# Two-layer hybrid model with retention, gated recurrence, differential attention and feed-forward

A Trainium2 kernel in Tile, and a series of changes to it. Each change is traced through the code, then its result is given.

The kernel first traces its instructions into `_Plan`, which records dependencies by tile and span in `add` and `_span`, and adds explicit edges through `queue`, `in_turn`, `behind` and `order`. A list scheduler then picks one order under the buffer counts of each tag, and `issue` emits the instructions in that order. Weights stream through `wraw`, `whi` and `wlo` tiles, and each main product is three TensorE matmuls on high and low parts, accumulated in the `main` PSUM tiles, or for `final` in `acc` and `bank` tiles. Retention, gated recurrence and differential attention run as side groups between these products, using `slot` tiles, `bank` and `acc` PSUM banks, and the `tp` temporaries. `values` evacuates a value product into a `vsrc` tile, and `to_tokens` turns it token-major into `vt` for the heads to read.

## The inputs

The reference program's inputs, by name, type and shape:

~~~text
x: float32 [1, 256, 1024]
meta: float32 [16, 1024]
norm_mix_g: float32 [2, 1024]
w_in: float32 [2, 1024, 13312]
w_branch: float32 [2, 3, 1024, 1024]
w_out: float32 [2, 1024, 1024]
hg_lb: float32 [2, 1024]
da_lambda: float32 [2, 4, 64]
da_subln_g: float32 [2, 128]
norm_ffn_g: float32 [2, 1024]
w_ffn_in: float32 [2, 1024, 5632]
ffn_conv_w: float32 [2, 3, 5632]
ffn_conv_b: float32 [2, 5632]
w_ffn_out: float32 [2, 2816, 1024]
norm_final_g: float32 [1024]
~~~

## The kernel

This version passes the check below. Parts that the changes do not touch are left out, as marked.

~~~python
import bisect
import heapq
import math
from contextlib import ExitStack
import numpy as np
import concourse.bass as bass
import concourse.tile as tile
from concourse import mybir
from concourse.bass_isa import ReduceOp
F32 = mybir.dt.float32
F32R = mybir.dt.float32r
U8 = mybir.dt.uint8
AF = mybir.ActivationFunctionType
ALU = mybir.AluOpType
PSUM = bass.MemoryType.PSUM
ADD, SUB, MUL = ALU.add, ALU.subtract, ALU.mult
P = 128
DEPTH = 2
META = 16
SEQ = 256
T = META + SEQ
D = 1024
KD = D // P
FF = 2816
FK = FF // P
EPS = 1e-6
THETA = 10000.0
RET_HEADS, RET_DK = 4, 128
DA_DH = 64
MASKED = -1e30
LEVELS = (64, 32, 16, 8, 4, 2, 1)
TAIL = T - 2 * P
BANK = 512
CHUNK_TILES = 8
SLOTS = 14
LEAD = 6.0
MARGIN = 12.0
EARLY = 12.0
DEFER = 4
WARM = 11
MARKS = "+!*"
LATE = 3
HOLD, PULL = 3.0, 8.0
BACK = 0.09
SURE = 0.3
BASE = {"rq": 0, "rk": 4, "rv": 8, "rg": 16, "hq": 24, "hf": 32, "hi": 40, "hg": 48,
        "dq": 56, "dk": 64, "dv": 72, "m0": 80, "m1": 88, "m2": 96}
def _pairs(name, lo, hi):
    return [(name, j) for j in range(lo, hi)]
ORDER = (
    _pairs("hq", 0, 2) + _pairs("hf", 0, 4) + _pairs("hg", 0, 4) + _pairs("hi", 0, 2)
    + [("+hga", 0), ("!hga", 0), ("+hgoa", 0)]
    + _pairs("hq", 2, 4)
    + [("+hgb", 0)]
    + _pairs("rg", 0, 4) + _pairs("rq", 0, 2) + _pairs("rk", 0, 2) + _pairs("hi", 2, 4)
    + _pairs("rv", 0, 4)
    + [("!hgoa", 0), ("+ret", 0)]
    + _pairs("dq", 0, 2) + _pairs("m0", 0, 4)
    + [("!hgb", 0)]
    + _pairs("dv", 0, 2)
    + [("+hgob", 0)]
    + _pairs("dk", 0, 2)
    + [("+daa", 0), ("*b0", 0), ("!ret", 0), ("!hgob", 0)]
    + _pairs("dq", 2, 4) + _pairs("b0", 0, 4) + _pairs("dk", 2, 4) + _pairs("dv", 2, 4)
    + [("+dab", 0)]
# ... lines 66 to 72 left out
def _ktiles(name):
    return FK if name == "fo" else KD
def _ks(name):
    ks = list(range(_ktiles(name)))
    if name in BASE or name == "fi":
        return ks
    blocks = [ks[i : i + 4][::-1] for i in range(0, len(ks), 4)]
    if name == "wo":
        blocks[-1] = [5, 4, 7, 6]
    return sum(blocks, [])
def _turns(li):
# ... lines 84 to 87 left out
    if li == 0:
        groups[:2] = [pairs[:2]]
    turned = [[x] for n in (BASE, ("fi",)) for x in [x for x in pairs if x[0] in n][DEFER - 1 : DEFER]]
    out = []
    for group in groups:
        if group == [("fo", 3)]:
            out.append([("fo", 3, k, f) for f in range(2) for k in _ks("fo")])
        else:
# ... lines 96 to 98 left out
            out[-1] += [x + (k, f) for x in group for k in ks[nk // 2 :] for f in range(2)]
            if group in turned:
                out[-1] = out[-1][nk:] + out[-1][:nk]
    if li == DEPTH - 1:
        out.append([("fo", j, k, f) for k in range(FK) for j in range(KD // 2) for f in range(2)])
    return out
STREAM = sum(2 * _ktiles(n) for n, _ in ORDER if n[0] not in MARKS)
LINE = 256
BEGIN = 64
BLOCK = 64
WIDE = 320
ROOM = CHUNK_TILES * P + LINE // 4
T0 = META - 2
FULL = ("rk", "rv", "hf", "hi", "dk", "dv")
APART = (64, 160)
# ... lines 114 to 164 left out
def _rope_perm(d):
    out = []
    for q in range(d // 32):
        out += list(range(16 * q, 16 * q + 16))
        out += list(range(d // 2 + 16 * q, d // 2 + 16 * q + 16))
    return np.array(out)
def _columns(name, tile_):
    c = np.arange(tile_ * P, (tile_ + 1) * P)
    if name in ("rq", "rk"):
        return c[_rope_perm(128)]
    if name in ("dq", "dk"):
        p = _rope_perm(64)
        return c[np.concatenate([p, 64 + p])]
    return c
# ... lines 179 to 199 left out
def _rope_tables(d, reps):
    f = np.float32
    inv = f(THETA) ** (-np.arange(0, d, 2, dtype=f) / f(d))
    ang = np.arange(T, dtype=f)[None, :] * inv[:, None].astype(f)
    cos, sin = np.cos(ang).astype(f), np.sin(ang).astype(f)
    perm = _rope_perm(d)
    c = np.concatenate([cos, cos])[perm]
    s = np.concatenate([-sin, sin])[perm]
    return np.tile(c, (reps, 1)), np.tile(s, (reps, 1))
C_COS_R, C_SIN_R, C_COS_D, C_SIN_D, C_MASK, C_IDENT, C_OWN, C_DECT, C_FIRST, C_SUM, C_MAP, C_END = \
    np.cumsum([0, T, T, T, T, T, P, P, P, 4 * META, 4 * META, 2]).tolist()
def _constants():
# ... lines 212 to 216 left out
    c[:, C_MASK + T - P : C_MASK + T] = np.where(k[None, :] <= k[:, None], 0.0, MASKED)
    c[:, C_IDENT : C_IDENT + P] = np.eye(P, dtype=f)
    lg = np.log1p(-np.exp2(-5.0 - np.arange(RET_HEADS, dtype=f))).astype(f)
    def decay(keys, queries):
        gap = (queries[None, :] - keys[:, None]).astype(f)
        d = np.exp(lg[None, :, None] * np.maximum(gap, 0)[:, None, :]) * f(RET_DK ** -0.5)
        return np.where(gap[:, None, :] >= 0, d, 0).astype(f)
# ... lines 224 to 234 left out
    def level(s, keys, queries):
        q, key = np.arange(queries)[None, :], np.arange(keys)[:, None]
        return ((key // (2 * s) == q // s) & (key % (2 * s) < s)).astype(f)
    def odd(keys, queries):
        return (np.arange(keys)[:, None] == 2 * np.arange(queries)[None, :] + 1).astype(f)
    def even(keys, queries):
        return (np.arange(keys)[:, None] == np.arange(queries)[None, :] // 2 * 2).astype(f)
    lev = np.zeros((P, 2 * 64 + 192), f)
    block = [level(s, 32, 16) for s in LEVELS[2:6]] + [odd(32, 16), even(32, 32)]
    lev[:, :112] = np.tile(np.concatenate(block, axis=1), (4, 1))
    inner = [even(TAIL, 16), level(2, TAIL, 8), odd(TAIL, 8), level(4, TAIL, 8), level(8, TAIL, 8)]
    lev[:64, 2 * 64 :] = np.concatenate([np.kron(np.eye(4, dtype=f), x) for x in inner], axis=1)
    return c, dec, lev
S_GM, S_GF, S_LB, S_SUB, S_CW, S_CB, S_LAM, S_END = np.cumsum(
    [0, DEPTH * KD, DEPTH * KD, DEPTH * 8, DEPTH, DEPTH * 3 * 2 * FK, DEPTH * 2 * FK,
     DEPTH * 4 * DA_DH]).tolist()
def _small(norm_mix_g, norm_ffn_g, hg_lb, da_subln_g, ffn_conv_w, ffn_conv_b,
           da_lambda):
    def feat(a):
        a = a.reshape(-1, a.shape[-1] // P, P)
        return a.transpose(2, 0, 1).reshape(P, -1)
    parts = [feat(norm_mix_g), feat(norm_ffn_g), feat(hg_lb), feat(da_subln_g),
             feat(ffn_conv_w), feat(ffn_conv_b),
             np.broadcast_to(da_lambda.reshape(1, -1), (P, da_lambda.size))]
    return np.ascontiguousarray(np.concatenate(parts, axis=1))
def _layout(x, meta, norm_mix_g, w_in, w_branch, w_out, hg_lb, da_lambda, da_subln_g,
            norm_ffn_g, w_ffn_in, ffn_conv_w, ffn_conv_b, w_ffn_out, norm_final_g):
    h = np.concatenate([meta, x[0]], axis=0).T.reshape(KD, P, T).transpose(1, 0, 2)
    c, dec, lev = _constants()
    return {
        "h": np.ascontiguousarray(h).reshape(P, KD * T),
        "w": _stream(w_in, w_branch, w_out, w_ffn_in, w_ffn_out),
        "small": _small(norm_mix_g, norm_ffn_g, hg_lb, da_subln_g, ffn_conv_w,
                        ffn_conv_b, da_lambda),
        "const": c, "dec": dec, "lev": lev,
        "gl": np.ascontiguousarray(np.broadcast_to(norm_final_g.reshape(1, D), (P, D))),
    }
class _Op:
    __slots__ = ("engine", "run", "cost", "key", "func", "tiles", "need", "after", "ready", "fed")
    def __init__(self, engine, run, cost, key, func):
        self.engine, self.run, self.cost, self.key, self.func = engine, run, cost, key, func
        self.tiles, self.need, self.after, self.ready, self.fed = set(), 0, [], 0.0, 0.0
class _Plan:
    CROSS = 0.4
    FREE = 0.5
    SWITCH = 1.3
    SETS = {AF.Exp: "le", AF.Ln: "le", AF.Silu: "silu", AF.Sigmoid: "sigmoid"}
    def __init__(self, tc):
        self.tc, self.nc = tc, tc.nc
        self.ops, self.seen, self.tag, self.room = [], {}, {}, {}
        self.key = 0.0
        self.group = None
        self.psum = set()
        self.main = []
    def tile(self, pool, shape, dtype, tag, bufs, name):
        t = pool.tile(shape, dtype, tag=tag, name=name, bufs=bufs)
        n = t.tensor.name
        self.seen[n] = []
        if tag in ("main", "bank", "acc"):
            self.psum.add(n)
        self.tag[n] = tag
        self.room[tag] = bufs
        return t
    def _span(self, ap):
        step = ap.ap[0][0]
        lo = ap.offset % step
        hi = lo + 1 + sum((n - 1) * abs(s) for s, n in ap.ap[1:])
        if ap.tensor.name in self.psum:
            lo, hi = lo // BANK * BANK, -(-hi // BANK) * BANK
        return ap.tensor.name, lo, hi
    def add(self, engine, run, cost, outs, ins, func=None):
        op = _Op(engine, run, cost, self.key, func)
        deps = set()
        for aps, write in ((ins, False), (outs, True)):
            for ap in aps:
                n, lo, hi = self._span(ap)
                if n not in self.seen:
                    continue
                op.tiles.add(n)
                keep = []
                for e in self.seen[n]:
                    if e[0] < hi and lo < e[1] and (write or e[3]):
                        deps.add(e[2])
                        if write and lo <= e[0] and e[1] <= hi:
                            continue
                    keep.append(e)
                keep.append((lo, hi, op, write))
                self.seen[n] = keep
        deps.discard(op)
        op.need = len(deps)
        for d in deps:
            d.after.append(op)
        self.ops.append(op)
        if self.group is not None:
            self.group.append(op)
        return op
    def hold(self, *tiles):
        for t in tiles:
            self.ops[-1].tiles.add(t.tensor.name)
    def queue(self, first, last):
        first.need += 1
        last.after.append(first)
    def in_turn(self, ops):
        taken, last = {}, {}
        for op in ops:
            for n in sorted(op.tiles):
                tag = self.tag[n]
                if n in taken:
                    self.queue(op, taken[n])
                    continue
                taken[n] = op
                if last.get(tag, op) is not op:
                    self.queue(op, last[tag])
                last[tag] = op
    def spread(self, ops, a, b):
        total = sum(o.cost + 0.25 for o in ops)
        at = 0.0
        for o in ops:
            o.key = a + (b - a) * at / total
            at += o.cost + 0.25
    def order(self):
        times, mains = [m.key for m in self.main], set(self.main)
        for op in self.ops:
            i = bisect.bisect_right(times, op.key - EARLY) - 1
            if i >= 0 and op not in mains:
                self.queue(op, self.main[i])
        left = {}
        for op in self.ops:
            for n in op.tiles:
                left[n] = left.get(n, 0) + 1
# ... lines 365 to 372 left out
        def push(op):
            nonlocal count
            count += 1
            heapq.heappush(later[op.engine], (op.ready, count, op))
        for op in self.ops:
            if op.need == 0:
                push(op)
        def start(op, t):
            want = {}
            for n in op.tiles:
                if n not in held:
                    want[self.tag[n]] = want.get(self.tag[n], 0) + 1
            for tag, k in want.items():
                if len(free[tag]) < k:
                    return None
                t = max(t, sorted(free[tag])[k - 1])
            return t
        def rank(op, t):
            if op.engine == "pe" and op not in mains:
                return op.key - PULL if beside and op.fed + SURE <= t else op.key + HOLD
            late = 8.0 if op.func in self.SETS and self.SETS[op.func] != tables else 0.0
            return op.key + late
# ... lines 395 to 456 left out
    def issue(self):
        order = [None] + self.order()
        with self.tc.manual_schedule():
            for op in order:
                if op is None:
                    self.nc.scalar.preload_act_table_set("natural_log_exp_and_others")
                else:
                    op.run()
class _Engine:
    def __init__(self, plan, engine, name, fixed, each):
        self.plan, self.engine, self.name, self.fixed, self.each = plan, engine, name, fixed, each
# ... lines 468 to 495 left out
class _Weights:
    def __init__(self, plan, pool, w, act, dve, sp):
        self.plan, self.pool, self.w = plan, pool, w
        self.act, self.dve, self.sp = act, dve, sp
        self.used = 0
        self.places = _places()
    def part(self, t, at, two, one, outer, inner):
        return bass.AP(t.tensor, t.offset + at, [list(t.ap[0]), [max(two, 1), outer], [one, inner], [1, P]])
    def next(self):
        c, i = divmod(self.used, CHUNK_TILES)
        self.used += 1
        if i == 0:
            due = self.plan.key
            room = [P, ROOM]
            raw = self.plan.tile(self.pool, [P, CHUNK_TILES * P], F32, "wraw", 3, f"wraw{c}")
            hi = self.plan.tile(self.pool, room, F32R, "whi", 4, f"whi{c}")
            lo = self.plan.tile(self.pool, room, F32R, "wlo", 4, f"wlo{c}")
# ... lines 513 to 528 left out
    def chunk(self):
        for _ in range(CHUNK_TILES):
            self.next()
        return self.cut
def build(tc, a, depth=DEPTH, probe=None):
    with ExitStack() as ctx:
        plan = _Plan(tc)
        _trace(ctx, tc, plan, a, depth, probe or {})
        plan.issue()
    return plan
def _trace(ctx, tc, plan, a, depth, probe):
# ... lines 540 to 546 left out
    cp = ctx.enter_context(tc.tile_pool(name="cp", bufs=1))
    wp = ctx.enter_context(tc.tile_pool(name="wp", bufs=3))
    sp = ctx.enter_context(tc.tile_pool(name="sp", bufs=SLOTS))
    gp = ctx.enter_context(tc.tile_pool(name="gp", bufs=3))
    tp = ctx.enter_context(tc.tile_pool(name="tp", bufs=2))
    mp = ctx.enter_context(tc.tile_pool(name="mp", bufs=2, space=PSUM))
    bp = ctx.enter_context(tc.tile_pool(name="bp", bufs=2, space=PSUM))
    weights = _Weights(plan, wp, a["w"], act, dve, sync)
    serial = [0]
    def new(pool_, shape, dt, tag, bufs, name):
        serial[0] += 1
        return plan.tile(pool_, shape, dt, tag, bufs, f"{name}_{serial[0]}")
    def fixed(shape, name, dt=F32):
        return new(cp, shape, dt, name, 1, name)
    def slot(name, dt=F32):
        return new(sp, [P, 4 * T], dt, "slot", SLOTS, name)
    def slot4(name, dt=F32):
        return slot(name, dt).rearrange("p (a t) -> p a t", a=4)
    def gate_tile(name):
        return new(gp, [P, KD, T], F32, "gate", 3, name)
    def temp(cols, tag, bufs=2):
        return new(tp, [P, cols], F32, tag, bufs, tag)
    def temp2(tag, bufs=2):
        return temp(2 * T, tag, bufs).rearrange("p (a t) -> p a t", a=2)
    def bank(name):
        return new(bp, [P, 512], F32, "bank", 2, name)
    def acc_bank(name):
        return new(bp, [P, 512], F32, "acc", 2, name)
    def tt(out, x, y, op):
        dve.tensor_tensor(out=out, in0=x, in1=y, op=op)
    def stt(out, x, s, y, op0, op1):
        dve.scalar_tensor_tensor(out=out, in0=x, scalar=s, in1=y, op0=op0, op1=op1)
    def ts(out, x, s1, s2, op0, op1=ALU.bypass):
        dve.tensor_scalar(out=out, in0=x, scalar1=s1, scalar2=s2, op0=op0, op1=op1)
    def pair(t, n=2):
        return t.unsqueeze(1).to_broadcast([t.shape[0], n, t.shape[1]])
    def note(name, t):
        if name in probe:
            sync.dma_start(probe[name], t)
# ... lines 586 to 607 left out
    def ones(value, name):
        t = fixed([P, P], name)
        pool.memset(t, value)
        return t
# ... lines 612 to 622 left out
    def x_tile(k, folded):
        return tuple(t[:, k % 4, :] for t in xs[1 if k >= 4 else 2 if folded else 0])
# ... lines 625 to 627 left out
    def lambda_init(li):
        return 0.8 - 0.6 * math.exp(-0.3 * li)
# ... lines 630 to 656 left out
    def rsqrt(out, ms, scale=1.0):
        act.activation(out, ms, AF.Ln, bias=eps, scale=scale)
        act.activation(out, out, AF.Exp, scale=-0.5)
    class Norm:
        def __init__(self, g, first=0, adds=dve):
            self.g, self.first, self.adds = g, first, adds
            self.acc = temp2("sum", 1)[:, :, first:]
            self.rest = None
            self.folded = False
            self.pairs = 0
        def take(self, ks):
            for k in ks:
                hi, lo = x_tile(k, False)
                act.activation(hi, h[:, k, :], AF.Identity, scale=self.g[:, k : k + 1])
                stt(lo, h[:, k, :], self.g[:, k : k + 1], hi.bitcast(F32), MUL, SUB)
        def square(self, ks):
            x = h[:, ks[0] : ks[-1] + 1, self.first :]
            if ks[0] == 0:
                act.activation(self.acc, x, AF.Square)
                return
            sq = temp2("two_c", 1)[:, : len(ks), self.first :]
            act.activation(sq, x, AF.Square)
            if ks[-1] == KD - 1 and len(ks) == 1:
                self.rest = sq[:, 0, :]
            else:
                acc = self.acc[:, : len(ks), :]
                self.adds.tensor_tensor(out=acc, in0=acc, in1=sq, op=ADD)
        def mean(self):
            tt(self.acc[:, 0, :], self.acc[:, 0, :], self.acc[:, 1, :], ADD)
            self.ps = bank("ms")[:, self.first : T]
            pe.matmul(self.ps, ones_d, self.acc[:, 0, :], start=True, stop=self.rest is None)
        def finish(self):
            if self.rest is None:
                self.mean()
            else:
                pe.matmul(self.ps, ones_d, self.rest, start=False, stop=True)
            rsqrt(rstd[:, self.first :], self.ps)
        def next(self):
            self.pairs += 1
            if self.pairs != DEFER + 1:
                return
            self.folded = True
            ys = []
            for k in range(KD):
# ... lines 701 to 705 left out
                plan.key = clock[0] - 6.0 + 0.7 * k
                hi, lo = x_tile(k, True)
                act.activation(hi, y, AF.Identity, scale=self.g[:, k : k + 1])
                stt(lo, y, self.g[:, k : k + 1], hi.bitcast(F32), MUL, SUB)
    def le_set():
        silus = [op for op in plan.ops if op.func == AF.Silu]
        op = plan.add("act", None, 0.0, [], [], AF.Ln)
        for before in silus:
            plan.queue(op, before)
    clock = [0.0]
    ahead = []
    def products(xs, name, j, t0=0):
# ... lines 718 to 721 left out
        tiles = turns.pop(0)
        main = lambda: new(mp, [P, 2, 512], F32, "main", 2, "main")[:, :, t0:T]
        ps = {i: main() for i in sorted({x[1] for x in tiles})}
        to = {x: ps[x[0]][:, x[1], :] for x in {x[1::2] for x in tiles}}
# ... lines 726 to 735 left out
            def run(o=to[i, f], wh=wh, wl=wl, hi=hi, lo=lo, first=not begun, last=left[i, f] == 0):
                nc.tensor.matmul(o, wh, hi, start=first, stop=False)
                nc.tensor.matmul(o, wh, lo, start=False, stop=False)
                nc.tensor.matmul(o, wl, hi, start=False, stop=last)
            plan.main.append(plan.add("pe", run, cost, [to[i, f]], [wh, wl, hi, lo]))
            clock[0] += cost
        plan.key = clock[0] - 1.0
        if (name, j) == ("fo", 3):
            return [to[j, f] for f in range(2)]
        ahead.extend(ps[i] for i in ps if i != j)
        return ps[j]
    def evacuate(out, ps):
        factor = pair(rstd[:, T - ps.shape[2] :])
        if norm.folded:
            act.activation(out, ps, AF.Copy)
        elif norm.adds is pool and norm.pairs == 1:
            act.activation(out, ps, AF.Copy)
            plan.key += 2.0
            pool.tensor_tensor(out=out, in0=out, in1=factor, op=MUL)
        else:
            tt(out, ps, factor, MUL)
    def rotate(out, ps, table):
        t0 = T - ps.shape[2]
        sh = temp2("two_c", 1)[:, :, t0:]
        dve.stream_shuffle(sh, ps, mask=[(i + 16) % 32 for i in range(32)])
        tt(out, ps, pair(const[:, 2 * table * T + t0 : (2 * table + 1) * T]), MUL)
        tt(sh, sh, pair(const[:, (2 * table + 1) * T + t0 : (2 * table + 2) * T]), MUL)
        tt(out, out, sh, ADD)
    def split(hi, lo, x):
        act.activation(hi, x, AF.Copy)
        tt(lo, x, hi.bitcast(F32), SUB)
    def to_tokens(src, vt, e):
        pt = bank("vt").rearrange("p (f c e) -> p f c e", f=2, c=2)
        for f in range(2):
            for c in range(2):
                pe.transpose(pt[:, f, c, :], src[:, f, c * P : (c + 1) * P], ident)
        for f in range(2):
            act.activation(vt[:, :, e + f * P : e + (f + 1) * P], pt[:, f], AF.Copy)
    def tail_tokens(tails):
        pm = bank("vm")
        pe.transpose(pm[:, :P], tails, ident)
        vs = temp(P, "vs", 4)
        act.activation(vs, pm[:, :P], AF.Copy)
        return vs
    def inverse(r, sq, n):
        pool.partition_all_reduce(r, sq, P, ReduceOp.add)
        rsqrt(r, r, 1.0 / n)
    def split_blocks(name, blocks, t0):
        his, los = [], []
        for x in blocks:
            hi, lo = slot4(name + "hi", F32R), slot4(name + "lo", F32R)
            split(hi[:, :, t0:], lo[:, :, t0:], x[:, :, t0:])
            his.append(hi)
            los.append(lo)
        return lambda k: (his[k // 4][:, k % 4, :], los[k // 4][:, k % 4, :])
    for li in range(depth):
        last = li == depth - 1
        turns = _turns(li)
        t0 = T0 if last else 0
        if li == 0:
            norm = Norm(small[:, S_GM : S_GM + KD], adds=pool)
            for k in range(KD):
                plan.key = 1.4 * k - 4.0
                norm.take([k])
            for j in range(4):
                plan.key = 1.0 + 2.5 * j
                norm.square([2 * j, 2 * j + 1])
            norm.finish()
            plan.key = 45.0 + EARLY
            parameters()
        st = {}
        def ret_tail():
            q, k = (st[n][:, :, 2 * P :].unsqueeze(1).to_broadcast([P, 2, 4, TAIL]) for n in ("rq", "rk"))
            ks = temp(P, "tw")
            twice = lambda t: t.rearrange("p (e h t) -> p e h t", e=2, h=4)
            pool.tensor_copy(twice(ks), k)
            s1 = bank("s1")[:, :P]
            pe.matmul(twice(s1), ks, q, start=True, stop=True)
            w = temp(P, "tw")
            tt(w, s1, const[:, C_DECT : C_DECT + P], MUL)
            o = acc_bank("ro")[:, :P]
            pe.matmul(o, st["rvs"], w, start=True, stop=True)
            st["ro"] = temp(P, "tw")
            act.activation(st["ro"], o, AF.Copy)
        def ret_head(hd):
            q, k, vt, gate = st["rq"], st["rk"], st["rvt"], st["rg"]
            if hd == 0:
                st["dec"] = slot4("dec")
                sync.dma_start(st["dec"].rearrange("p h t -> p (h t)"), a["dec"])
            dec = st["dec"][:, hd, :]
            s1 = bank("s1")
            a1 = temp(T + P + TAIL, "wts")
            parts = ((0, t0, t0, dec[:, t0:]), (P, P, T, dec[:, : P + TAIL]))
            for k0, q0, at, _ in parts:
                pe.matmul(s1[:, at : at + T - q0], k[:, hd, k0 : k0 + P], q[:, hd, q0:], start=True, stop=True)
                plan.hold(a1)
            for _, q0, at, by in parts:
                tt(a1[:, at : at + T - q0], s1[:, at : at + T - q0], by, MUL)
            os = [acc_bank("ro") for _ in range(2)]
            sq = temp2("sum", 1)
            for e in range(2):
                o = os[e]
                ec = slice((hd * 2 + e) % 4 * P, (hd * 2 + e) % 4 * P + P)
                v = vt[(hd * 2 + e) // 4]
                pe.matmul(o[:, t0:T], v[:, 0, ec], a1[:, t0:T], start=True, stop=False)
                pe.matmul(o[:, P:T], v[:, 1, ec], a1[:, T : T + P + TAIL], start=False, stop=True)
            for e in range(2):
                i = (e * 4 + hd) * TAIL
                tt(os[e][:, 2 * P : T], os[e][:, 2 * P : T], st["ro"][:, i : i + TAIL], ADD)
            for e in range(2):
                act.activation(sq[:, e, t0:], os[e][:, t0:T], AF.Square)
            tt(sq[:, 0, t0:], sq[:, 0, t0:], sq[:, 1, t0:], ADD)
            r = temp(T, "hr")
            inverse(r[:, t0:], sq[:, 0, t0:], 2 * P)
            for e in range(2):
                g = gate[:, hd * 2 + e, t0:]
                y = temp(T, "ho")[:, t0:]
                tt(y, os[e][:, t0:T], r[:, t0:], MUL)
                tt(g, y, g, MUL)
        def hg_heads(b):
            hs = range(4)
            col = lambda t, hd: t[:, li, 4 * b + hd : 4 * b + hd + 1]
            k, q = st[f"hf{b}"], st[f"hq{b}"]
            total = st[f"he{b}"]
            for hd in hs:
                ts(total[:, hd, :], total[:, hd, :], col(keep, hd), col(floor, hd), MUL, ADD)
                ts(k[:, hd, :], k[:, hd, :], col(keep, hd), None, MUL)
            at = slot4("at")
            tail = slice(2 * P, T)
            kt = temp(4 * 4 * TAIL, "kt", 1).rearrange("p (l h t) -> p l h t", l=4, h=4)
            qt = temp(12 * TAIL, "qt", 1)
            qt1, qt2 = (qt[:, c : c + 64].rearrange("p (h t) -> p h t", h=4) for c in (0, 64))
            qt4, qt8 = (qt[:, c : c + 32].rearrange("p (h t) -> p h t", h=4) for c in (128, 160))
            am = temp(4 * TAIL, "am", 3)
            amh = am[:64].rearrange("p (h t) -> p h t", h=4)
            near = temp(8 * 32, "near", 1).rearrange("p (g t) -> p g t", g=8)
            pool.memset(at, 0.0)
            pool.memset(am, 0.0)
            pool.memset(near, 0.0)
            def halves(t, s, end=2 * P):
                return t[:, :, :end].rearrange("p h (n two s) -> p h n two s", two=2, s=s)
            def right(t, s):
                return halves(t, s, t.shape[2])[:, :, :, 1, :]
            def fill(out, mask, x):
                s = out.shape[3]
                mask = mask.rearrange("p (n s) -> p n s", s=s).unsqueeze(1).to_broadcast([P, 8, 16 // s, s])
                dve.copy_predicated(out, mask, x.rearrange("p g (n s) -> p g n s", s=s))
            def blocks(calls, out, *moving):
                def run():
                    for o, keys, x in calls:
                        nc.tensor.matmul(o, keys, x, start=True, stop=True)
                plan.add("pe", run, 0.02 * len(calls) + 0.3, [out], [k, *moving])
            def quarters(out, moving, x):
                return blocks([(out[32 * t : 32 * t + 32, 2 * hd + c], k[:, hd, c * P + 32 * t : c * P + 32 * t + 32], x(hd, c, t))
                               for hd in hs for c in range(2) for t in range(4)], out, moving)
            extra = slot("extra")
            odd = extra[:, : 8 * P].rearrange("p (h c t) -> p h c t", h=4, c=2)
            act.activation(qt2[:, :, 8:], right(q[:, :, tail], 1)[:, :, :, 0], AF.Copy)
            act.activation(odd[:, :, :, 64:], q[:, :, : 2 * P].rearrange("p h (c n two) -> p h c n two", c=2, two=2)[:, :, :, :, 1], AF.Copy)
            tt(right(q, 1), right(q, 1), right(total, 1), MUL)
            room, at0 = slot("tot"), 0
            for i, s in reversed(list(enumerate(LEVELS))):
                pl = bank("lev")
                wide = pl[:, :256].rearrange("p (g t) -> p g t", g=8)
                some = pl[:, :128].rearrange("p (g t) -> p g t", g=8)
                tokens = lambda c, t: slice(c * P + 32 * t, c * P + 32 * t + 32)
                if s == 1:
                    quarters(wide, q, lambda hd, c, t: q[:, hd, tokens(c, t)])
                    dve.copy_predicated(near, lev[:, 80:112].unsqueeze(1).to_broadcast([P, 8, 32]), wide)
                elif s == 2:
                    act.activation(odd[:, :, :, :64].rearrange("p h c (n s) -> p h c n s", s=2),
                                   q[:, :, : 2 * P].rearrange("p h (c n two s) -> p h c n two s", c=2, two=2, s=2)[:, :, :, :, 1, :], AF.Copy)
                    quarters(wide.rearrange("p g (two t) -> p g two t", two=2), odd,
                             lambda hd, c, t: odd[:, hd, c, :].rearrange("p (two t) -> p two t", two=2)[:, :, 16 * t : 16 * t + 16])
                    fill(right(near, 2), lev[:, 48:64], wide[:, :, :16])
                    fill(right(near, 1), lev[:, 64:80], wide[:, :, 16:])
                elif s < 32:
                    quarters(some.rearrange("p g (n s) -> p g n s", s=s), q, lambda hd, c, t: right(q[:, hd : hd + 1, tokens(c, t)], s)[:, 0])
                    fill(right(near, s), lev[:, 16 * (i - 2) : 16 * (i - 1)], some)
                elif s == 32:
                    for t in range(4):
                        here = slice(32 * t, 32 * t + 32)
                        act.activation(at[here, :, : 2 * P].rearrange("p h (c t) -> p h c t", c=2)[:, :, :, here],
                                       near[here].rearrange("p (h c) t -> p h c t", c=2), AF.Copy)
                    far = some.rearrange("p (h two) t -> p h (two t)", two=2)
                    blocks([(far[64 * n + 32 * c : 64 * n + 32 * c + 32, hd], k[:, hd, c * P + 64 * n : c * P + 64 * n + 32],
                             q[:, hd, c * P + 64 * n + 32 : c * P + 64 * n + 64]) for hd in hs for n in range(2) for c in range(2)], far, q)
                    for n in range(2):
                        for c in range(2):
                            x = far[64 * n + 32 * c : 64 * n + 32 * c + 32]
                            to = at[64 * n : 64 * n + 32, :, c * P + 64 * n + 32 : c * P + 64 * n + 64]
                            if c:
                                act.activation(to, x, AF.Copy)
                            else:
                                dve.tensor_copy(to, x)
# ... lines 931 to 1032 left out
        def da_head(b, hd):
# ... lines 1034 to 1042 left out
            def scores():
                for q0, nk, at in tiles:
                    for m in range(2):
                        half = slice(64 * m, 64 * m + 64)
                        nc.tensor.matmul(ss[m][:, at : at + nk], q[half, hd, q0 : q0 + P], k[half, hd, :nk], start=True, stop=True)
            plan.add("pe", scores, 0.95, [x[:, : T + P + META] for x in ss], [q[:, hd, :], k[:, hd, :]])
            plan.hold(*sb, a1)
# ... lines 1050 to 1066 left out
            w = sb[0]
            wt = bank("wt")
            def turn(wt=wt, w=w):
                for i, c in enumerate((0, P, T)):
                    nc.tensor.transpose(wt[:, i * P : (i + 1) * P], w[:, c : c + P], ident)
            plan.add("pe", turn, 0.33, [wt[:, : 3 * P]], [w[:, : T + P]])
            act.activation(a1[:, META + P : T + P], wt[:, : 2 * P], AF.Copy)
            act.activation(a1[:, META : META + P], wt[:, 2 * P : 3 * P], AF.Copy)
            for g, c in ((0, 2 * P), (1, T + P)):
                pool.tensor_copy(st[f"dt{b}"][:, g, hd, :], w[:, c : c + TAIL])
            o = acc_bank("do")
            ec = slice(hd * P, hd * P + P)
            pe.matmul(o[:, t0:T], vt[:, 0, ec], a1[:, t0:T], start=True, stop=False)
            pe.matmul(o[:, P + META : T], vt[:, 1, ec], a1[:, T : T + P], start=False, stop=True)
            for g, c in ((0, 2 * P), (1, P)):
                act.activation(st[f"do{b}"][:, g, hd, :], o[:, c : c + TAIL], AF.Copy)
            sub_norm(out[:, hd, t0 : 2 * P], o[:, t0 : 2 * P])
        def sub_norm(out, o):
            n = o.shape[1]
            sq = temp(T, "hsq")[:, :n]
            act.activation(sq, o, AF.Square)
            r = temp(T, "hr")[:, :n]
            inverse(r, sq, P)
            stt(out, o, subg[:, li : li + 1], r, MUL, MUL)
        def da_tail(b):
            o, out = st[f"do{b}"].rearrange("p g h t -> p (g h t)"), st[f"da{b}"]
            wt = bank("wt")
            pe.transpose(wt[:, :P], st[f"dt{b}"].rearrange("p g h t -> p (g h t)"), ident)
            w = temp(P, "tw")
            blocks = lambda t: t.rearrange("p (h t) -> p h t", t=TAIL)
            tt(blocks(w), pair(wt[:, P - TAIL : P], 8), blocks(const[:, C_OWN : C_OWN + P]), MUL)
            x = acc_bank("do")[:, :P]
            pe.matmul(x, st[f"dvs{b}"], w, start=True, stop=True)
            tt(o, o, x, ADD)
            y = temp(P, "tw")
            sub_norm(y, o)
            for g, c in ((0, 2 * P), (1, P)):
                pool.tensor_copy(out[:, :, c : c + TAIL], y[:, g * 4 * TAIL : (g + 1) * 4 * TAIL].rearrange("p (h t) -> p h t", h=4))
        jobs, chains = [], {}
        def behind(f, until, apart=1):
            plan.group = ops = []
            rest = f()
            plan.group = None
            plan.in_turn(ops)
            mine = chains.setdefault(until[:2], [])
            mine.append(ops)
            if len(mine) > apart:
                plan.queue(ops[0], mine[-1 - apart][-1])
            jobs.append((until, clock[0], ops))
            return rest
        def settle(name):
            mine = [x for x in jobs if x[0] == name]
            jobs[:] = [x for x in jobs if x[0] != name]
            n = len(mine)
            for i, (_, begin, ops) in enumerate(mine):
                begin = max(begin, mine[0][1])
                span = clock[0] - MARGIN - begin
                step = span / (n + 1)
                plan.spread(ops, begin + i * step, begin + (i + 2) * step if n > 1 else begin + span)
        def block(name):
            if name not in st:
                st[name] = slot4(name)
            return st[name]
        def values(ps, vt, e):
            src = temp2("vsrc")
            evacuate(src, ps)
            plan.key += 2.0
            to_tokens(src, vt, e)
            return src
        def final():
            turns.pop(0)
            le_set()
            hi, lo = st["ghi"], st["glo"]
            accs = [[acc_bank("fo") for _ in range(2)], [bank("fo") for _ in range(2)]]
            plan.key = clock[0] - 6.0
            gain = gate_tile("gain").rearrange("p k t -> p (k t)")[:, :D]
            sync.dma_start(gain, a["gl"])
            y = gate_tile("y").rearrange("p k t -> p (k t)")[:, : 2 * D].rearrange("p (t d) -> p t d", t=2)
            sq = gate_tile("sq").rearrange("p k t -> p (k t)")[:, : 2 * D].rearrange("p (t d) -> p t d", t=2)
            tokens = lambda t: slice(META + t * P, META + (t + 1) * P)
            plan.key = clock[0] - 1.0
            for t in range(2):
                for k in range(KD):
                    pe.matmul(accs[t][k // 4][:, k % 4 * P : (k % 4 + 1) * P], h[:, k, tokens(t)], ident, is_transpose=True, start=k % 4 == 0, stop=False)
            cost = 3 * (BANK / 2400 + 0.012)
            groups = [(t, c) for t in range(2) for c in range(2)]
            chunks = {}
            order = [(k, t, c) for k in range(FK - LATE) for t, c in groups]
            order += [(k, t, c) for t, c in groups for k in range(FK - LATE, FK)]
            red = temp(12, "dm")
            for k, t, c in order:
                plan.key = clock[0]
                if k not in chunks:
                    chunks[k] = weights.chunk()
                cols = slice(c * BANK, (c + 1) * BANK)
# ... lines 1162 to 1164 left out
                def run(o=o, wh=wh, wl=wl, gh=gh, gl=gl, end=k == FK - 1):
                    nc.tensor.matmul(o, gh, wh, start=False, stop=False)
                    nc.tensor.matmul(o, gl, wh, start=False, stop=False)
                    nc.tensor.matmul(o, gh, wl, start=False, stop=end)
# ... lines 1169 to 1181 left out
                stt(y[:, t, cols], o, ms[3], gain[:, cols], MUL, MUL)
                act.activation(y[:, t, :BANK], y[:, t, :BANK], AF.Copy, scale=ms[3])
                for c, queue in ((1, sync), (0, act_queue)):
                    cols = slice(c * BANK, (c + 1) * BANK)
                    queue.dma_start(a["out"][:, t * D + c * BANK : t * D + (c + 1) * BANK], y[:, t, cols])
        for name, j in ORDER:
            if name == "+ret":
                behind(ret_tail, "ret", 2)
                for hd in range(RET_HEADS):
                    behind(lambda: ret_head(hd), "ret", 2)
            elif name in ("+hga", "+hgb"):
                b = "ab".index(name[3])
                st[f"hgo{b}"] = behind(lambda: hg_heads(b), "hg" + name[3])
            elif name in ("+hgoa", "+hgob"):
                behind(st["hgo" + str("ab".index(name[4]))], "hgo" + name[4])
            elif name in ("+daa", "+dab"):
                b = "ab".index(name[3])
                st[f"da{b}"] = slot4("da")
                behind(lambda: da_first(b), "da", 2)
                for hd in range(4):
                    behind(lambda: da_head(b, hd), "da", 2)
                behind(lambda: da_tail(b), "da", 2)
            elif name[0] == "!":
                settle(name[1:])
# ... lines 1206 to 1214 left out
            if name[0] in MARKS:
                continue
            two = slice(2 * (j % 2), 2 * (j % 2) + 2)
            both = slice(2 * j, 2 * j + 2)
            if name in BASE:
                lo = 0 if name in FULL else t0
                ps = products(lambda k: x_tile(k, norm.folded), name, j, lo)
                if name in ("rg", "hg", "m0", "m1", "m2"):
                    if j == 0:
# ... lines 1224 to 1345 left out
def kernel(**inputs):
# ... lines 1347 to 1351 left out
    for name, v in arrays.items():
        feed[f"in_{name}"] = v
        args[name] = nc.dram_tensor(f"in_{name}", v.shape, mybir.dt.from_np(v.dtype), kind="ExternalInput").ap()
    args["out"] = nc.dram_tensor("out", (P, 2 * D), F32, kind="ExternalOutput").ap()
# ... lines 1356 to 1361 left out
~~~

## The check

Each version is built for the chip and then run in the instruction-level simulator with its race detector on. The run must end, and the outputs must be finite and agree with the reference within bounds. A version can fail by a data race (a PSUM bank conflict among them), a semaphore race, a deadlock, NaN or inf, wrong values, a read of memory that it has not written, or a refusal by the build. The simulator fills memory that was never written with NaN and refuses most reads of bytes that still belong to an earlier tile. Tile gives a tile its slot at its first write; tiles of one tag take their slots in the order in which the code first writes them, while other ready work may be reordered; a deadlock over slots is found when the kernel is built.

## Change 1, to the kernel above

This one passes the check and is taken as given; some later changes start from it.

~~~diff
--- before.py
+++ after.py
@@ -10,6 +10,8 @@
 F32 = mybir.dt.float32
 F32R = mybir.dt.float32r
 U8 = mybir.dt.uint8
+BF16 = mybir.dt.bfloat16
+U16 = mybir.dt.uint16
 AF = mybir.ActivationFunctionType
 ALU = mybir.AluOpType
 PSUM = bass.MemoryType.PSUM
@@ -32,7 +34,7 @@
 TAIL = T - 2 * P
 BANK = 512
 CHUNK_TILES = 8
-SLOTS = 14
+SLOTS = 12
 LEAD = 6.0
 MARGIN = 12.0
 EARLY = 12.0
@@ -765,12 +767,19 @@
         act.activation(hi, x, AF.Copy)
         tt(lo, x, hi.bitcast(F32), SUB)
     def to_tokens(src, vt, e):
-        pt = bank("vt").rearrange("p (f c e) -> p f c e", f=2, c=2)
+        def planes(name):
+            return new(tp, [P, 2, 4 * P], U16, name, 2, name)
+        words = lambda t: t.bitcast(U16)
+        by_half = lambda t: words(t).rearrange("p c (x two) -> p c x two", two=2)
+        apart, turned = planes("apart"), planes("turned")
+        for i in range(2):
+            pool.tensor_copy(apart[:, i].rearrange("p (f x) -> p f x", f=2), by_half(src[:, :, : 2 * P])[:, :, :, i])
+        for i in range(2):
+            sync.dma_start(turned[:, i].rearrange("p (b x) -> p b x", x=P), apart[:, i], transpose=True)
         for f in range(2):
-            for c in range(2):
-                pe.transpose(pt[:, f, c, :], src[:, f, c * P : (c + 1) * P], ident)
-        for f in range(2):
-            act.activation(vt[:, :, e + f * P : e + (f + 1) * P], pt[:, f], AF.Copy)
+            for i in range(2):
+                pool.tensor_copy(by_half(vt[:, :, e + f * P : e + (f + 1) * P])[:, :, :, i],
+                                 turned[:, i, 2 * P * f : 2 * P * (f + 1)].rearrange("p (c x) -> p c x", c=2))
     def tail_tokens(tails):
         pm = bank("vm")
         pe.transpose(pm[:, :P], tails, ident)
~~~

## Change 2, on top of change 1

This one passes the check and is taken as given; a later change starts from it.

~~~diff
--- before.py
+++ after.py
@@ -10,7 +10,6 @@
 F32 = mybir.dt.float32
 F32R = mybir.dt.float32r
 U8 = mybir.dt.uint8
-BF16 = mybir.dt.bfloat16
 U16 = mybir.dt.uint16
 AF = mybir.ActivationFunctionType
 ALU = mybir.AluOpType
@@ -34,7 +33,7 @@
 TAIL = T - 2 * P
 BANK = 512
 CHUNK_TILES = 8
-SLOTS = 12
+SLOTS = 13
 LEAD = 6.0
 MARGIN = 12.0
 EARLY = 12.0
@@ -303,6 +302,8 @@
         hi = lo + 1 + sum((n - 1) * abs(s) for s, n in ap.ap[1:])
         if ap.tensor.name in self.psum:
             lo, hi = lo // BANK * BANK, -(-hi // BANK) * BANK
+        if ap.dtype == U16:
+            lo, hi = lo / 2, hi / 2
         return ap.tensor.name, lo, hi
     def add(self, engine, run, cost, outs, ins, func=None):
         op = _Op(engine, run, cost, self.key, func)
@@ -768,18 +769,16 @@
         tt(lo, x, hi.bitcast(F32), SUB)
     def to_tokens(src, vt, e):
         def planes(name):
-            return new(tp, [P, 2, 4 * P], U16, name, 2, name)
-        words = lambda t: t.bitcast(U16)
-        by_half = lambda t: words(t).rearrange("p c (x two) -> p c x two", two=2)
+            return new(tp, [P, 4 * T], U16, "vsrc", 4, name)[:, : 8 * P].rearrange("p (i x) -> p i x", i=2)
         apart, turned = planes("apart"), planes("turned")
+        halves = lambda t, i: t.bitcast(U16).rearrange("p a (x two) -> p a x two", two=2)[:, :, :, i]
         for i in range(2):
-            pool.tensor_copy(apart[:, i].rearrange("p (f x) -> p f x", f=2), by_half(src[:, :, : 2 * P])[:, :, :, i])
+            pool.tensor_copy(apart[:, i].rearrange("p (c f x) -> p c f x", c=2, f=2),
+                             halves(src[:, :, : 2 * P], i).rearrange("p f (c x) -> p c f x", c=2))
         for i in range(2):
             sync.dma_start(turned[:, i].rearrange("p (b x) -> p b x", x=P), apart[:, i], transpose=True)
-        for f in range(2):
-            for i in range(2):
-                pool.tensor_copy(by_half(vt[:, :, e + f * P : e + (f + 1) * P])[:, :, :, i],
-                                 turned[:, i, 2 * P * f : 2 * P * (f + 1)].rearrange("p (c x) -> p c x", c=2))
+        for i in range(2):
+            pool.tensor_copy(halves(vt[:, :, e : e + 2 * P], i), turned[:, i].rearrange("p (c x) -> p c x", c=2))
     def tail_tokens(tails):
         pm = bank("vm")
         pe.transpose(pm[:, :P], tails, ident)
@@ -826,6 +825,7 @@
             pe.matmul(o, st["rvs"], w, start=True, stop=True)
             st["ro"] = temp(P, "tw")
             act.activation(st["ro"], o, AF.Copy)
+            st["rot"] = plan.ops[-1]
         def ret_head(hd):
             q, k, vt, gate = st["rq"], st["rk"], st["rvt"], st["rg"]
             if hd == 0:
@@ -847,6 +847,7 @@
                 ec = slice((hd * 2 + e) % 4 * P, (hd * 2 + e) % 4 * P + P)
                 v = vt[(hd * 2 + e) // 4]
                 pe.matmul(o[:, t0:T], v[:, 0, ec], a1[:, t0:T], start=True, stop=False)
+                plan.queue(plan.ops[-1], st["rot"])
                 pe.matmul(o[:, P:T], v[:, 1, ec], a1[:, T : T + P + TAIL], start=False, stop=True)
             for e in range(2):
                 i = (e * 4 + hd) * TAIL
@@ -1137,7 +1138,7 @@
                 st[name] = slot4(name)
             return st[name]
         def values(ps, vt, e):
-            src = temp2("vsrc")
+            src = temp2("vsrc", 4)
             evacuate(src, ps)
             plan.key += 2.0
             to_tokens(src, vt, e)
~~~

## Change 3, on top of change 1

This one passes the check and is taken as given; a later change starts from it.

~~~diff
--- before.py
+++ after.py
@@ -773,13 +773,13 @@
         by_half = lambda t: words(t).rearrange("p c (x two) -> p c x two", two=2)
         apart, turned = planes("apart"), planes("turned")
         for i in range(2):
-            pool.tensor_copy(apart[:, i].rearrange("p (f x) -> p f x", f=2), by_half(src[:, :, : 2 * P])[:, :, :, i])
+            pool.tensor_copy(words(apart[:, i]).rearrange("p (f x) -> p f x", f=2), by_half(src[:, :, : 2 * P])[:, :, :, i])
         for i in range(2):
             sync.dma_start(turned[:, i].rearrange("p (b x) -> p b x", x=P), apart[:, i], transpose=True)
         for f in range(2):
             for i in range(2):
                 pool.tensor_copy(by_half(vt[:, :, e + f * P : e + (f + 1) * P])[:, :, :, i],
-                                 turned[:, i, 2 * P * f : 2 * P * (f + 1)].rearrange("p (c x) -> p c x", c=2))
+                                 words(turned[:, i, 2 * P * f : 2 * P * (f + 1)]).rearrange("p (c x) -> p c x", c=2))
     def tail_tokens(tails):
         pm = bank("vm")
         pe.transpose(pm[:, :P], tails, ident)
~~~

## Change 4, on top of change 3

~~~diff
--- before.py
+++ after.py
@@ -768,7 +768,7 @@
         tt(lo, x, hi.bitcast(F32), SUB)
     def to_tokens(src, vt, e):
         def planes(name):
-            return new(tp, [P, 2, 4 * P], U16, name, 2, name)
+            return new(tp, [P, 2, 4 * P], BF16, name, 2, name)
         words = lambda t: t.bitcast(U16)
         by_half = lambda t: words(t).rearrange("p c (x two) -> p c x two", two=2)
         apart, turned = planes("apart"), planes("turned")
~~~

The change declares the `apart` and `turned` planes BF16 instead of U16, with the pool copies still viewing them through `words`. Two things are to be checked: whether both pool copies see U16 on each side so that no value is converted, and whether the DMA transpose on BF16 patterns carries arbitrary 16-bit patterns through unchanged.

Both pool copies name U16 on each side: `words(apart[:, i])` against `by_half(src[:, :, : 2 * P])`, and `by_half(vt...)` against `words(turned...)`. With one dtype, U16, on each side, the integers pass unchanged. A BF16 element is also two bytes, so offsets, steps and spans keep their numbers. The copies fill all 4 * P = 512 columns of each plane, so `apart` has no unwritten bytes. No value is converted here.

The transpose takes `apart[:, i]` without `words`, so it reads BF16. Plane 0 holds the low half of each float32 value, sixteen mantissa bits, and BF16 takes bits 14 to 7 of them as an exponent. Exponent 255 with a nonzero mantissa is NaN: 2 * 127 = 254 of the 65,536 patterns. The plane has 128 * 512 = 65,536 elements, so finite values in `src` put NaN into `apart`, met when the first DMA reads it.

The Trainium skill, on the page "DMA: Bandwidth & Descriptors", has the X-bar hardware reorder data and names no conversion of values in it. The check nevertheless fails a version on NaN.

Verdict: it produces NaN or inf.

Result: the version produced NaN or inf.

~~~text
NonfiniteError: apart_56_197 has 241 nan elements, 0.36773681640625%
~~~

## Change 5, on top of change 1

~~~diff
--- before.py
+++ after.py
@@ -768,7 +768,7 @@
         tt(lo, x, hi.bitcast(F32), SUB)
     def to_tokens(src, vt, e):
         def planes(name):
-            return new(tp, [P, 2, 4 * P], U16, name, 2, name)
+            return new(tp, [P, 2, 4 * P], BF16, name, 2, name)
         words = lambda t: t.bitcast(U16)
         by_half = lambda t: words(t).rearrange("p c (x two) -> p c x two", two=2)
         apart, turned = planes("apart"), planes("turned")
@@ -779,7 +779,7 @@
         for f in range(2):
             for i in range(2):
                 pool.tensor_copy(by_half(vt[:, :, e + f * P : e + (f + 1) * P])[:, :, :, i],
-                                 turned[:, i, 2 * P * f : 2 * P * (f + 1)].rearrange("p (c x) -> p c x", c=2))
+                                 words(turned[:, i, 2 * P * f : 2 * P * (f + 1)]).rearrange("p (c x) -> p c x", c=2))
     def tail_tokens(tails):
         pm = bank("vm")
         pe.transpose(pm[:, :P], tails, ident)
~~~

The change declares the `apart` and `turned` planes BF16 and reads `turned` through `words` in the copies into `vt`. Two things are to be checked: whether the pool copy from the U16 halves of `src` into `apart` preserves the bits, and whether the copy from `turned` into `vt` receives the 16-bit patterns the DMA transpose wrote.

The first pool copies read `by_half(src[:, :, : 2 * P])[:, :, :, i]`, which is U16, and write `apart[:, i]`, which is now BF16 with no `words` around it. The Trainium skill's "GPSIMD Engine Reference" says that the ordinary elementwise path computes in fp32, so each half is taken as an integer from 0 to 65,535 and rounded to BF16's eight significant bits. The upper half of 1.0 is 0x3F80, the integer 16256, and its BF16 pattern is 0x467E. The upper half of -1.0 is 0xBF80, 49024, which rounds to 49152, pattern 0x4740. The bits are not preserved, and the sign is lost.

Integers up to 65,536 are finite in BF16, so the transposes carry no NaN. The copy into `vt` has U16 on both sides and delivers the patterns exactly as the DMA wrote them. In `vt`, 1.0 has therefore become 16256.0 and -1.0 has become 49152.0.

`ret_head` and `da_head` multiply by these values. The `inverse` normalisation rescales the results but cannot restore signs, so the output is finite and wrong.

Verdict: it gives wrong values.

Result: the version gave wrong values.

~~~text
output 0 (1, 256, 1024): relative error 1.388e+00 (under 2e-2 is asked for); farthest at (0, 254, 14): -30.298229217529297 for 27.86918830871582
~~~

## Change 6, to the kernel above

~~~diff
--- before.py
+++ after.py
@@ -10,6 +10,7 @@
 F32 = mybir.dt.float32
 F32R = mybir.dt.float32r
 U8 = mybir.dt.uint8
+U16 = mybir.dt.uint16
 AF = mybir.ActivationFunctionType
 ALU = mybir.AluOpType
 PSUM = bass.MemoryType.PSUM
@@ -301,6 +302,8 @@
         hi = lo + 1 + sum((n - 1) * abs(s) for s, n in ap.ap[1:])
         if ap.tensor.name in self.psum:
             lo, hi = lo // BANK * BANK, -(-hi // BANK) * BANK
+        if ap.dtype == U16:
+            lo, hi = lo / 2, hi / 2
         return ap.tensor.name, lo, hi
     def add(self, engine, run, cost, outs, ins, func=None):
         op = _Op(engine, run, cost, self.key, func)
@@ -817,6 +820,7 @@
             pe.matmul(o, st["rvs"], w, start=True, stop=True)
             st["ro"] = temp(P, "tw")
             act.activation(st["ro"], o, AF.Copy)
+            st["rot"] = plan.ops[-1]
         def ret_head(hd):
             q, k, vt, gate = st["rq"], st["rk"], st["rvt"], st["rg"]
             if hd == 0:
@@ -838,6 +842,7 @@
                 ec = slice((hd * 2 + e) % 4 * P, (hd * 2 + e) % 4 * P + P)
                 v = vt[(hd * 2 + e) // 4]
                 pe.matmul(o[:, t0:T], v[:, 0, ec], a1[:, t0:T], start=True, stop=False)
+                plan.queue(plan.ops[-1], st["rot"])
                 pe.matmul(o[:, P:T], v[:, 1, ec], a1[:, T : T + P + TAIL], start=False, stop=True)
             for e in range(2):
                 i = (e * 4 + hd) * TAIL
~~~

The change adds a `U16` name, halves spans of U16 patterns in `_span`, and queues each first `ro` matmul of `ret_head` behind `st["rot"]`, the last operation of `ret_tail`. Two things are to be checked: whether the new edge closes no cycle with the `in_turn`, `behind` and `acc` ordering, and whether the `ap.dtype` test leaves spans of existing patterns as they were.

`plan.queue(plan.ops[-1], st["rot"])` adds eight edges in each layer, from the last activation of `ret_tail` to one matmul per `e` and head. `ret_tail` is traced first, `add` looks only at earlier operations, and `in_turn` stays inside one group. Through `order` the activation follows a main matmul keyed at least 12 lower; the mains between "+ret" and "!ret" read `x_tile`, which `ret_head` does not write. No path leads from a head back.

`acc` has 2 buffers. Head 0 keeps `os[0]` until `st["ro"]` is added, so in any order that completes its `e` = 1 matmul takes the second buffer after `ret_tail` has used one. With `apart` 2, head 1 starts after `ret_tail`, head 2 after head 0, head 3 after head 1. Only `e` = 0 of head 0 is newly delayed: it takes its bank later, and the `a1` it waits with is needed by `e` = 1 anyway.

The printed tiles are F32 or F32R, and printed bitcasts go to F32. `ap.dtype == U16` is false for them, so `lo` and `hi` stay as computed.

Verdict: it passes the check.

Result: the version passed the check.

## Change 7, on top of change 2

~~~diff
--- before.py
+++ after.py
@@ -768,17 +768,16 @@
         act.activation(hi, x, AF.Copy)
         tt(lo, x, hi.bitcast(F32), SUB)
     def to_tokens(src, vt, e):
-        def planes(name):
-            return new(tp, [P, 4 * T], U16, "vsrc", 4, name)[:, : 8 * P].rearrange("p (i x) -> p i x", i=2)
-        apart, turned = planes("apart"), planes("turned")
+        there = vt[:, :, e : e + 2 * P]
         halves = lambda t, i: t.bitcast(U16).rearrange("p a (x two) -> p a x two", two=2)[:, :, :, i]
         for i in range(2):
-            pool.tensor_copy(apart[:, i].rearrange("p (c f x) -> p c f x", c=2, f=2),
+            pool.tensor_copy(there[:, i].bitcast(U16).rearrange("p (c f x) -> p c f x", c=2, f=2),
                              halves(src[:, :, : 2 * P], i).rearrange("p f (c x) -> p c f x", c=2))
+        turned = [src[:, i, : 2 * P].bitcast(U16) for i in range(2)]
         for i in range(2):
-            sync.dma_start(turned[:, i].rearrange("p (b x) -> p b x", x=P), apart[:, i], transpose=True)
+            sync.dma_start(turned[i].rearrange("p (b x) -> p b x", x=P), there[:, i].bitcast(U16), transpose=True)
         for i in range(2):
-            pool.tensor_copy(halves(vt[:, :, e : e + 2 * P], i), turned[:, i].rearrange("p (c x) -> p c x", c=2))
+            pool.tensor_copy(halves(there, i), turned[i].rearrange("p (c x) -> p c x", c=2))
     def tail_tokens(tails):
         pm = bank("vm")
         pe.transpose(pm[:, :P], tails, ident)
~~~

The change drops the plane tiles: `to_tokens` gathers halves into `vt`, DMA-transposes them back over `src`, and interleaves them into `vt`. Two things are to be checked: whether each overwrite of `src` and `there` is ordered after every read of the bytes it replaces, and whether later users of the returned `src` need only columns that the transposes leave untouched.

The gather copies read `halves(src[:, :, : 2 * P], i)`, a U16 span from i to i + 1055, halved to about 0 to 528. The transposes write `turned[i]`, halved to 0 to 256 and 272 to 528. In `add` a write depends on every overlapping earlier access, so each transpose follows both gathers, and each final copy, spanning both blocks of `there`, follows both transposes. The overwrites are ordered.

`src` leaves `values` only by `return src`, after `to_tokens`, so its caller gets it with columns 0 to 255 of both blocks replaced. `da_head` saves `w[:, c : c + TAIL]` at 2 * P and T + P. The second score block starts at T, so T + P is key 128, and rows 64 to 127 of `st[f"dvs{b}"]` are values of tokens 128 to 143. The call that builds it is left out, but `tail_tokens` transposes feature-major columns, the layout of `src`, which points to the returned tile.

Columns 256 to 271 survive; 128 to 143 do not. Block 0 there holds paired low halves. Read as float32, its exponent is mantissa bits, all ones in one pattern of 256; of 128 * 16 = 2,048 such words about 8 can be expected to be NaN.

Verdict: it produces NaN or inf.

Result: the version produced NaN or inf.

~~~text
NonfiniteError: vsrc_204_489 has 13 nan elements, 0.3173828125%
~~~
